# A change to a kernel

A Trainium2 kernel in raw Bass. Each change is traced through the code before it is run; then its result is given, and at the end why.

## The inputs

From the reference program:

~~~python
D_MODEL = 1024
BATCH = 1
SEQ = 2048
DEPTH = 1
DEC_BATCH = 8
DEC_SEQ = 1
PAST_LEN = 8192
PAGE_SIZE = 128
MIX_WIDTH = D_MODEL
ATT_WIDTH = MIX_WIDTH // 2
SSM_WIDTH = MIX_WIDTH - ATT_WIDTH
HEAD_DIM = 64
N_ATT_HEADS = ATT_WIDTH // HEAD_DIM
SSM_GROUP_CH = 16
N_SSM_GROUPS = SSM_WIDTH // SSM_GROUP_CH
SSM_STATE = 64
IN_WIDTH = 3 * ATT_WIDTH + SSM_WIDTH
D_FF = 2816
CONV_W = 3
Q_BLOCK = 128
RMS_EPS = 1e-6
DT_MIN = 1e-3
DT_MAX = 1e-1
SB_BIAS_INIT = -6.0
kernel_name = "hymba_stickbreak_s5_convffn_step"
~~~

The reference program's inputs, by name, type and shape:

~~~text
x_prompt: float32 [1, 2048, 1024]
x_sample: float32 [8, 1, 1024]
cache_k: float32 [1, 640, 128, 8, 64]
cache_v: float32 [1, 640, 128, 8, 64]
state_ssm_re: float32 [1, 8, 32, 64]
state_ssm_im: float32 [1, 8, 32, 64]
state_ffn_conv: float32 [1, 8, 2, 2816]
page_table: int32 [8, 64]
g_pre_mix: float32 [1, 1024]
w_in: float32 [1, 1024, 2048]
sb_bias: float32 [1, 8]
g_att_out: float32 [1, 512]
lam_re: float32 [1, 32, 64]
lam_im: float32 [1, 32, 64]
log_dt: float32 [1, 32]
b_re: float32 [1, 32, 64, 16]
b_im: float32 [1, 32, 64, 16]
c_re: float32 [1, 32, 16, 64]
c_im: float32 [1, 32, 16, 64]
d_skip: float32 [1, 32, 16]
w_glu: float32 [1, 512, 512]
g_ssm_out: float32 [1, 512]
w_out: float32 [1, 1024, 1024]
g_post_mix: float32 [1, 1024]
g_pre_ffn: float32 [1, 1024]
w_gate: float32 [1, 1024, 2816]
w_up: float32 [1, 1024, 2816]
conv_w: float32 [1, 3, 2816]
conv_b: float32 [1, 2816]
w_down: float32 [1, 2816, 1024]
g_post_ffn: float32 [1, 1024]
~~~

## The kernel

This version passes the check below. Parts that the changes do not touch are left out, as marked.

~~~python
import math
from contextlib import ExitStack
import concourse.bass as bass
from concourse import mybir
F32 = mybir.dt.float32
F32R = mybir.dt.float32r
I32 = mybir.dt.int32
ALU = mybir.AluOpType
ACT = mybir.ActivationFunctionType
AX = mybir.AxisListType
P = 128
D = 1024
KD = D // P
T = 2048
NS = 8
NT = T + NS
H, HD = 8, 64
AW = H * HD
QT = AW // P
G, GC, NP = 32, 16, 64
PAIRS = G // 2
# ... lines 22 to 26 left out
NPG = 64
CH = 512
# ... lines 29 to 42 left out
    def sb(self, name, shape, dt=F32):
        return self.ctx.enter_context(self.nc.sbuf_tensor(f"{self.name}_{name}", shape, dt))
# ... lines 45 to 48 left out
    def sem(self, name):
        self.signals.append(self.nc.alloc_semaphore(name=f"{self.name}_{name}"))
        return self.signals[-1]
# ... lines 52 to 65 left out
def project_qku(nc, A, keep, xh, xl):
    with ExitStack() as ctx:
# ... lines 68 to 81 left out
        bank = m.ps("bank", [P, 8, CH])
# ... lines 83 to 94 left out
        consts, waited = m.sem("consts"), m.sem("waited")
# ... lines 96 to 112 left out
        with nc.Block() as block:
# ... lines 114 to 151 left out
            def _(pool):
                pool.memset(ident[:], 0.0).then_inc(consts, 1)
                pool.memset(mhalf[:], -0.5).then_inc(consts, 1)
                pool.memset(eps[:], EPS).then_inc(consts, 1)
                pool.wait_ge(consts, 3)
                pool.affine_select(out=ident[:], in_=ident[:], compare_op=ALU.not_equal, fill=1.0, base=0,
                                   pattern=[[-1, P]], channel_multiplier=1).then_inc(consts, 1)
# ... lines 159 to 166 left out
            def _(act):
# ... lines 168 to 173 left out
                def high(t):
                    _, n, cols = place(t)
                    act.wait_ge(gained, t + 1)
                    act.activation(xh[:, :, cols], xg[:, t % 2, :, 0:n], ACT.Copy).then_inc(x_hi, 1)
                def split(x, i):
                    act.wait_ge(w_loaded[x], i * 16 + 16)
                    act.activation(wh[x][:], w[x][:], ACT.Copy).then_inc(w_hi[x], 1)
                def first_copy(x, r):
# ... lines 182 to 184 left out
                    if x == "q":
                        act.activation(qu_sb[:, o:o + n], bank[:, first, 0:n], ACT.Copy, scale=HD ** -0.5).then_inc(qk_evac, 1)
                    else:
# ... lines 188 to 190 left out
                        act.activation(k_sb[:, o:o + n], bank[:, second, 0:n], ACT.Copy).then_inc(qk_evac, 1)
                def sample_copy(i, n, after=0):
                    act.wait_ge(s_made, i * 3 + n + 1 + after)
                    act.activation(s_rows[:, n % 2, :], bank[:, S_BANK, sample_cols(n)], ACT.Copy).then_inc(s_copied, 1)
                act.wait_ge(consts, 4)
# ... lines 196 to 215 left out
                def out_copy(x, sb, i, first, stored, dram, scale):
                    sample_copy(i, first // PER)
                    act.wait_ge(stored, i * 16)
                    for tc in range(PER):
                        o, n = chunk(tc)
                        act.wait_ge(chunk_ready, i * 15 + first + tc + 1)
                        act.activation(sb[:, o:o + n], bank[:, tc, 0:n], ACT.Copy, scale=scale).then_inc(qk_evac, 1)
# ... lines 223 to 255 left out
            def _(dve):
# ... lines 257 to 274 left out
                def split(x, i):
                    dve.wait_ge(w_hi[x], i + 1)
                    dve.tensor_tensor(wl[x][:], w[x][:], wh[x][:].bitcast(F32), ALU.subtract).then_inc(w_lo[x], 1)
                norm(0)
                norm(1)
                dve.wait_ge(consts, 4)
# ... lines 281 to 321 left out
            def _(pe):
                pe.wait_ge(consts, 4)
# ... lines 324 to 342 left out
                def sample_part(x, n):
                    for k in range(KD):
                        q = k % GRP
                        mm = pe.matmul(bank[q * QUAD:(q + 1) * QUAD, S_BANK, sample_cols(n)], xs[:, k, :], w[x][:, k, :],
                                       start=(k < GRP), stop=(k >= KD - GRP), skip_group_check=True)
# ... lines 348 to 442 left out
def project_v(nc, A, keep, xh, xl, pre):
    with ExitStack() as ctx:
# ... lines 445 to 448 left out
        v_bank = m.ps("bank", [P, 4, AW])
        bank = m.ps("bank_pre", [P, 3, CH])
# ... lines 451 to 462 left out
        with nc.Block() as block:
# ... lines 464 to 503 left out
            def _(act):
                for k in range(KD):
                    act.wait_ge(w_loaded[k], 16)
                    act.activation(wvh[:, k, :], wv[:, k % WS, :], ACT.Copy).then_inc(w_hi, 1)
                for t in range(TILES):
# ... lines 509 to 512 left out
                    act.activation(vtok[0:n, t % VS, :], v_bank[0:n, t % 4, :], ACT.Copy).then_inc(v_copied, 1)
# ... lines 514 to 517 left out
            def _(dve):
                for k in range(KD):
                    dve.wait_ge(w_hi, k + 1)
                    dve.tensor_tensor(wvl[:, k, :], wv[:, k % WS, :], wvh[:, k, :].bitcast(F32), ALU.subtract).then_inc(w_lo, 1)
# ... lines 522 to 530 left out
                def cmul(out_re, out_im, a_re, a_im, b_re, b_im, t0, t1, t2, t3):
# ... lines 532 to 535 left out
                    free(tt(out_re, t0, t1, ALU.subtract))
                    chain(tt(out_im, t2, t3, ALU.add))
                dve.wait_ge(params, 48)
                dve.tensor_copy(raw[:, 2, :].rearrange("a (t p) -> a t p", t=2), ldt[:, :, None].to_broadcast([PAIRS, 2, NP])
# ... lines 540 to 576 left out
                for a, n in ((1, 1), (2, 2), (4, 4)):
                    by = [pw[:, r, a, :][:, None, :].to_broadcast([P, n, PAIRS]) for r in range(2)]
# ... lines 579 to 593 left out
                chain(tt(s(13), s(10), s(11), ALU.subtract))
# ... lines 595 to 598 left out
                wide = lambda x: x[:, :, None].to_broadcast([P, PAIRS, GC])
                cmul(bb[:, 0], bb[:, 1], b_raw[:, 0], b_raw[:, 1], wide(s(14)), wide(s(15)), *small)
                def over_steps(out, x, y, px, py, n, op, negate):
                    half = PAIRS // 2
                    by_t = lambda z: z[:, :, None, :].to_broadcast([P, half, n, GC])
                    by_c = lambda z: z.rearrange("p t a -> p a t")[:, :, :, None].to_broadcast([P, half, n, GC])
# ... lines 605 to 608 left out
                    if negate:
                        chain(stt(out, tmp[:, 0, 0:size], -1.0, tmp[:, 1, 0:size], ALU.mult, ALU.subtract))
# ... lines 611 to 613 left out
                for z in range(2):
# ... lines 615 to 617 left out
                    over_steps(flat(0), cT[:, 0, pa], cT[:, 1, pa], powers[0], powers[1], n, ALU.subtract, False)
# ... lines 619 to 650 left out
def stage_ssm(nc, A, keep, pre):
    with ExitStack() as ctx:
# ... lines 653 to 675 left out
        bank = m.ps("bank2", [P, 8, CH])
# ... lines 677 to 687 left out
        with nc.Block() as block:
# ... lines 689 to 726 left out
            def _(act):
                for j in range(8):
                    act.wait_ge(w_ready, j + 1)
                    act.activation(W[:, 8 * (j // 2) + j % 2:8 * (j // 2) + 8:2, :], bank[0:GC, j % 2, :].rearrange("p (g q) -> p g q", g=4),
                                   ACT.Copy).then_inc(w_copied, 1)
                for n in range(8):
                    act.wait_ge(bl_turned, n + 1)
                    act.activation(BLT[:, n // 4, 4 * (n % 4):4 * (n % 4) + 4, :],
                                   bank[:, 2 + n % 2, :].rearrange("p (a q) -> p a q", a=4), ACT.Copy).then_inc(bl_copied, 1)
# ... lines 736 to 739 left out
            def _(dve):
# ... lines 741 to 749 left out
                def cmul(out_re, out_im, a_re, a_im, b_re, b_im, t0, t1, t2, t3):
# ... lines 751 to 754 left out
                    free(tt(out_re, t0, t1, ALU.subtract))
                    chain(tt(out_im, t2, t3, ALU.add))
                n = L + 1
                def over_steps(out, x, y, px, py, n, op, negate):
                    by_t = lambda z: z[:, :, None, :].to_broadcast([P, PAIRS, n, GC])
                    by_c = lambda z: z.rearrange("p t a -> p a t")[:, :, :, None].to_broadcast([P, PAIRS, n, GC])
# ... lines 761 to 764 left out
                    if negate:
                        chain(stt(out, tmp[:, 0, 0:size], -1.0, tmp[:, 1, 0:size], ALU.mult, ALU.subtract))
# ... lines 767 to 769 left out
                over_steps(fl(0), bb[:, 0], bb[:, 1], pwd[:, 0, 1:n, :], pwd[:, 1, 1:n, :], L, ALU.subtract, False)
                over_steps(fl(1), bb[:, 0], bb[:, 1], pwd[:, 1, 1:n, :], pwd[:, 0, 1:n, :], L, ALU.add, False)
                dve.nop().then_inc(bl_ready, 1)
                chain(tt(dw, ident[0:GC, 0:GC][:, None, :].to_broadcast([GC, G, GC]),
                         dT[:, :, None].to_broadcast([GC, G, GC]), ALU.mult))
# ... lines 775 to 783 left out
                while step < NC:
                    by = [s(4 + r)[:, 0:LOW, None].to_broadcast([P, LOW, step]) for r in range(2)]
# ... lines 786 to 803 left out
                for a in range(PAIRS):
# ... lines 805 to 818 left out
                    tt(r_(2), r_(2), r_(3), ALU.subtract).then_inc(scan_steps, 1)
                    decay = rho8[:, a:a + 1].to_broadcast([P, NC])
# ... lines 821 to 831 left out
                    tt(Hs[:, 0, a, 1:NC + 1], r_(4), r_(5), ALU.subtract).then_inc(h_ready, 1)
# ... lines 833 to 835 left out
                lb = [pw[:, r, 1, :][:, :, None].to_broadcast([P, PAIRS, NS]) for r in range(2)]
# ... lines 837 to 918 left out
BP = 3
# ... lines 920 to 925 left out
def stage_attention(nc, A, keep):
    U = units()
    NU = len(U)
    FIRST = {c: U.index((c, 4 * c + 3)) for c in range(NCH)}
    LAST = {c: U.index((c, 0)) for c in range(NCH)}
    def cols(u):
        c, j = U[u]
# ... lines 933 to 938 stand in the diff
        m = Stage(nc, ctx, "att")
        ident = keep["ident"]
        NX, NW, NZ = 4, 4, 5
        row_last, row, row_next = (m.sb(n, [1, NPG], I32) for n in ("row_last", "row", "row_next"))
        table = m.sb("table", [1, NS, NPG], I32)
        qf, kf = m.sb("qf", [P, NCH, CH]), m.sb("kf", [P, NCH, CH])
        qhh, qlb, khl, kh1 = (m.sb(n, [P, T], F32R) for n in ("qhh", "qlb", "khl", "kh1"))
        vh = m.sb("vh", [P, T // P, HD])
        X = m.sb("X", [P, NX, CH])
        Wt = m.sb("Wt", [P, NW, CH])
# ... lines 949 to 961 stand in the diff
        qsT = m.sb("qsT", [P, QT, NS + 1])
        q_wide = m.sb("q_wide", [P, AW])
        qrep = m.sb("qrep", [P, QT, P])
        z_s, x_s, w_s = (m.sb(n, [P, H, NPG]) for n in ("z_s", "x_s", "w_s"))
        table_in = x_s[0:1].bitcast(I32)
        R = m.sb("R", [P, H, NPG + 1])
        heads = m.sb("heads", [P, AW])
        own = m.sb("own", [P, AW])
        att_s = m.sb("att_s", [P, QT, NS])
        bank = m.ps("bank3", [P, 8, CH])
        O_B, S_B = NZ, 7
        row_loaded, waited = m.sem("row_loaded"), m.sem("waited")
        table_loaded, table_ready = m.sem("table_loaded"), m.sem("table_ready")
        loaded, consts, wide_set = m.sem("loaded3"), m.sem("consts3"), m.sem("wide_set")
        bias_now_ready = m.sem("bias_now_ready")
        bias_rounded, bias_cut, bias_ready, b_filled = (m.sem(n) for n in ("bias_rounded", "bias_cut", "bias_ready", "b_filled"))
        q_padded, q_spread, q_turned, q_copied = (m.sem(n) for n in ("q_padded", "q_spread", "q_turned", "q_copied"))
# ... lines 979 to 984 stand in the diff
        k_loaded, v_loaded = m.sems("k_loaded", KSLOTS), m.sems("v_loaded", VSLOTS)
        spare_loaded = m.sems("spare_loaded", SPARE)
        k_used, k_summed, v_used = m.sem("k_used"), m.sem("k_summed"), m.sem("v_used")
        zb_s, x_s_ready, e_s, l_s, sp_s, r_s, sum_s, logw_s, w_s_ready = (
            m.sem(n) for n in ("zb_s", "x_s_ready", "e_s", "l_s", "sp_s", "r_s", "sum_s", "logw_s", "w_s_ready"))
        own_ready, col_ready, col_copied, att_stored = (m.sem(n) for n in ("own_ready", "col_ready", "col_copied", "att_stored"))
# ... lines 991 to 1000 left out
        def rounds(eng, body):
            body(0, range(NU), True, False, False)
            with eng.Fori(1, H - 1) as b:
                body(b, range(NU), False, False, False)
            body(H - 1, range(NU), False, True, False)
            body(H, range(LAGS), False, False, True)
# ... lines 1007 to 1009 left out
        def behind(b, s, n, first, rest):
            if s >= n:
                return (None, None) if rest else (b, s - n)
            return (None, None) if first else (b - 1, NU + s - n)
        def units_to(b, u, n, first):
            return None if first and u < n else b * NU + u - n + 1
        def start_qk(eng, b, c):
            i = NCH - 1 - c
            for x, src in ((qf, "qT"), (kf, "kT")):
                for half in range(2):
                    eng.dma_start(x[half * HD:(half + 1) * HD, i, :], A[src][bass.ds(b * HD, HD), c * CH:(c + 1) * CH]
# ... lines 1021 to 1026 left out
        with nc.Block() as block:
            @block.sync
            def _(sp):
                sp.dma_start(table_in, A["page_table"][:, :].rearrange("(o b) r -> o b r", o=1)).then_inc(table_loaded, 16)
                sp.dma_start(bias_all[:], A["sb_bias"].to_broadcast([P, H])).then_inc(loaded, 16)
# ... lines 1032 to 1041 left out
                def load_v_head(b, c):
                    if not (isinstance(b, int) and b == 0):
                        sp.wait_ge(av_done, (b - 1) * NU + LAST[c] + 1)
                        sp.nop().then_inc(waited, 1)
                    v = A["v_prompt"][0, 0].rearrange("(n p) h d -> p n (h d)", p=P)
                    sp.dma_start(vh[:, 4 * c:4 * c + 4, :], v[:, 4 * c:4 * c + 4, bass.ds(b * HD, HD)]).then_inc(v_piece[c], 16)
# ... lines 1048 to 1069 left out
                def round_(b, first, last):
# ... lines 1071 to 1075 left out
                    for n in range(NKK):
# ... lines 1077 to 1079 left out
                        elif not last:
# ... lines 1081 to 1095 left out
                with sp.Fori(1, H - 1) as b:
                    round_(b, False, False)
                round_(H - 1, False, True)
                for n in range(VSLOTS + KSLOTS, VSLOTS + SPARE):
                    load_v_spare(row, n, (qk_lo, H * 2 * NCH))
                for n in range(VSLOTS + SPARE, NKK):
                    load_v(row, n, (v_used, (H - 1) * NKK + n - VSLOTS + 1))
                sp.wait_ge(col_copied, NS)
                sp.dma_start(A["attT"].rearrange("(j p) n -> p j n", p=P)[:, :, T:NT], att_s[:]).then_inc(att_stored, 16)
                sp.wait_ge(att_stored, 16)
                for k in range(2):
                    sp.wait_ge(o_stored[k], 16 * H * 2)
            @block.gpsimd
# ... lines 1109 to 1124 stand in the diff
                sel(out=fillm[:], in_=fillm[:], compare_op=ALU.is_gt, fill=MASKED, base=0, pattern=[[1, P]],
                    channel_multiplier=-1).then_inc(consts, 1)
                pool.wait_ge(consts, 8)
                def sums_round(b):
                    for u in range(NU):
                        o, x = cols(u), X[:, u % NX, :]
                        if U[u][1] == 0:
                            continue
                        old, new = S[:, (u - 1) % 2, :], S[:, u % 2, :]
# ... lines 1134 to 1144 stand in the diff
            def _(act):
                act.add_instruction(mybir.InstLoadActFuncSet(name=nc.get_next_instruction_name(),
                                                             act_func_set_id=EXP_LN_SET, ins=[], outs=[]))
                start_qk(act, 0, NCH - 1)
                act.wait_ge(loaded, 32)
                act.activation(bias_part[:, 0, :], bias_all[:], ACT.Copy).then_inc(bias_rounded, 1)
                for n in range(1, BP):
                    act.wait_ge(bias_cut, n)
                    act.activation(bias_part[:, n, :], bias_left[:], ACT.Copy).then_inc(bias_rounded, 1)
                def split(b, c):
                    i = NCH - 1 - c
                    cs = slice(c * CH, (c + 1) * CH)
                    act.wait_ge(qk_loaded[i], 64 * (b + 1))
                    if not (isinstance(b, int) and b == 0):
                        act.wait_ge(z_ready, (b - 1) * NU + LAST[c] + 1)
                    act.activation(qhh[:, cs], qf[:, i, :], ACT.Copy).then_inc(qk_hi, 1)
# ... lines 1161 to 1169 stand in the diff
                    act.activation(q_wide[:], bank[:, S_B, :], ACT.Copy).then_inc(q_copied, 1)
                for c in (3, 2):
                    split(0, c)
                copy_queries(0)
                def round_(b, steps, first, last, rest):
                    for s in steps:
                        if not rest:
                            for at in splits(b, s, first, last):
                                split(*at)
                        if not rest:
                            x = X[:, s % NX, cols(s):]
                            act.wait_ge(z_ready, b * NU + s + 1)
                            if not first or s >= NX:
                                act.wait_ge(logw_ready, units_to(b, s, NX, first))
                                act.wait_ge(s_part, b * SUMS[-1] + (SUMS[s - NX] if s >= NX else SUMS[NU + s - NX] - SUMS[-1]))
# ... lines 1185 to 1190 stand in the diff
                            if not first or u >= NW:
                                act.wait_ge(av_done, units_to(r, u, NW, first))
                            act.activation(Wt[:, u % NW, cols(u):], bank[:, u % NZ, cols(u):], ACT.Exp).then_inc(w_ready, 1)
                        r, u = behind(b, s, LAG + 2, first, rest)
                        if u is not None and U[u][1] == 0:
                            c = U[u][0]
                            chunks = NCH - c
                            act.wait_ge(av_done, r * NU + u + 1)
                            act.wait_ge(o_copied, r * NCH + chunks - 1)
                            act.activation(o_odd[:], bank[HD:P, O_B + c % 2, :], ACT.Copy).then_inc(odd_copied, 1)
                        r, u = behind(b, s, LAG + 3, first, rest)
                        if u is not None and U[u][1] == 0:
                            c = U[u][0]
                            act.wait_ge(o_copied, r * NCH + NCH - c)
                            act.dma_start(A["attT"][bass.ds(r * HD, HD), c * CH:(c + 1) * CH], o_sb[:, c % 2, :]
# ... lines 1206 to 1211 left out
                        if s == Q_AT + 1 and not last and not rest:
# ... lines 1213 to 1220 left out
            def _(dve):
# ... lines 1222 to 1225 left out
                dve.wait_ge(consts, 8)
                for g in range(VG):
                    rows = slice(g * QUAD, (g + 1) * QUAD)
                    dve.tensor_copy(heads[rows, :].rearrange("p (h d) -> p h d", h=H),
                                    ident[rows, g * QUAD:g * QUAD + H][:, :, None].to_broadcast([QUAD, H, HD])).then_inc(heads_set, 1)
                for n in range(BP - 1):
                    dve.wait_ge(bias_rounded, n + 1)
                    tt(bias_left[:], (bias_left if n else bias_all)[:], bias_part[:, n, :].bitcast(F32), ALU.subtract).then_inc(bias_cut, 1)
                dve.wait_ge(bias_rounded, BP)
                for n in range(BP):
                    pick = ident[:, HD + n:HD + n + 1]
                    if n == 0:
                        ts(bias_rows[:], bias_part[:, n, :].bitcast(F32), pick, None, ALU.mult).then_inc(bias_ready, 1)
                    else:
                        dve.wait_ge(bias_ready, n)
                        stt(bias_rows[:], bias_part[:, n, :].bitcast(F32), pick, bias_rows[:], ALU.mult, ALU.add).then_inc(bias_ready, 1)
# ... lines 1242 to 1245 left out
                def keep_sequence(b):
                    dve.wait_ge(col_ready, b + 1)
                    tt(att_s[:, :, bass.ds(b, 1)], bank[:, S_B, 0:QT][:, :, None], one[:, None, :].to_broadcast([P, QT, 1]), ALU.mult
                       ).then_inc(col_copied, 1)
                def spread_queries(b):
                    dve.wait_ge(q_turned, b)
                    dve.tensor_copy(qrep[:], qsT[:, :, bass.ds(b, 1)].to_broadcast([P, QT, P])).then_inc(q_spread, 1)
                def set_bias(b):
                    dve.wait_ge(bias_ready, BP)
                    dve.wait_ge(b_filled, b * NCH)
                    dve.tensor_copy(bias_now[:], bias_rows[:, bass.ds(b, 1)]).then_inc(bias_now_ready, 1)
                def split(b, c):
                    i = NCH - 1 - c
                    cs, low = slice(c * CH, (c + 1) * CH), slice(HD, P)
                    dve.wait_ge(qk_hi, b * 3 * NCH + 3 * i + 3)
                    tt(qlb[0:HD, cs], qf[0:HD, i, :], qhh[0:HD, cs].bitcast(F32), ALU.subtract).then_inc(qk_lo, 1)
                    tt(khl[low, cs], kf[low, i, :], khl[low, cs].bitcast(F32), ALU.subtract).then_inc(qk_lo, 1)
# ... lines 1263 to 1266 left out
                def round_(b, steps, first, last, rest):
                    for s in steps:
                        if not rest:
                            for at in splits(b, s, first, last):
                                split(*at)
                        def softplus():
                            r, u = behind(b, s, 1, first, rest)
                            if u is None:
                                return
                            x, z = X[:, u % NX, cols(u):], bank[:, u % NZ, cols(u):]
                            dve.wait_ge(l_ready, r * NU + u + 1)
                            stt(x, x, LN_TOP, z, ALU.min, ALU.max).then_inc(sp_ready, 1)
                        if s == BIAS_AT and not rest and not last:
                            set_bias(b + 1)
                        if s == 0 or not rest:
                            softplus()
                        r, u = behind(b, s, LAG + 2, first, rest)
                        if u is not None and U[u][1] == 0:
# ... lines 1285 to 1292 left out
                            tt(o_sb[:, c % 2, alone:], bank[0:HD, O_B + c % 2, alone:], o_odd[:, alone:], ALU.add).then_inc(o_copied, 1)
                        if rest:
                            continue
                        if s < NKK:
# ... lines 1297 to 1305 left out
                            tt(pr, Kr[:, kk % KSLOTS], q_wide[:, None, :].to_broadcast([P, PP, AW]), ALU.mult
# ... lines 1307 to 1310 left out
                            dve.tensor_reduce(z_s[:, :, kk * PP:(kk + 1) * PP].rearrange("p h r -> p r h"),
                                              prod[:, kk % 2, :].rearrange("p (k h d) -> p k h d", k=PP, h=H), AX.X, ALU.add
# ... lines 1313 to 1317 left out
                        if s == K_END:
                            dve.wait_ge(k_summed, (b + 1) * NKK)
                            tt(z_s[:], z_s[:], bias_all[:, :, None].to_broadcast([P, H, NPG]), ALU.add).then_inc(zb_s, 1)
# ... lines 1321 to 1323 left out
                        if s == K_END + 2:
# ... lines 1325 to 1327 left out
                            for h in range(H):
                                dve.tensor_tensor_scan(R[:, h, 1:], one[:].to_broadcast([P, NPG]), x_s[:, h, :], 0.0,
# ... lines 1330 to 1332 left out
                        if s == K_END + 5:
                            dve.wait_ge(sum_s, b + 1)
                            tt(z_s[:], bank[:, S_B, :].rearrange("p (h r) -> p h r", h=H), z_s[:], ALU.add).then_inc(logw_s, 1)
# ... lines 1336 to 1339 left out
            def _(pe):
                pe.wait_ge(consts, 8)
                def samples_v(b, n, last_seq=False):
# ... lines 1343 to 1353 left out
                    for i in (n - 1, n):
                        for k in range(PP):
                            g = (i % 2) * PP + k
                            page = spare_page(i, k) if spare else Vr[:, i % VSLOTS, k, :]
                            mm = pe.matmul(bank[g * QUAD:g * QUAD + H, S_B, :], w_s[:, :, i * PP + k], page,
                                           start=(n == 1), stop=(n == NKK - 1), skip_group_check=True)
# ... lines 1360 to 1371 left out
                turn_queries(0)
                def round_(b, steps, first, last_head, rest):
                    for s in steps:
                        if not rest:
                            c, j = U[s]
                            o = cols(s)
                            if c == NCH - 1 and j % 4 == 3:
# ... lines 1379 to 1385 stand in the diff
                                mm = pe.matmul(bank[:, s % NZ, o:], key[:, j * P:(j + 1) * P], part[:, c * CH + o:(c + 1) * CH],
                                               start=(q == 0), stop=(q == 1))
                                if q == 0 and diag(s):
                                    pe.matmul(bank[:, s % NZ, o:o + P], ident[:], fillm[:], start=False, stop=False,
                                              skip_group_check=True)
                            mm.then_inc(z_ready, 1)
                        r, u = behind(b, s, LAG, first, rest)
                        if u is not None:
                            c, j = U[u]
                            o = cols(u)
                            pe.wait_ge(sp_ready, r * NU + u + 1)
# ... lines 1397 to 1403 stand in the diff
                            last.then_inc(logw_ready, 1)
                        r, u = behind(b, s, LAG + 1, first, rest)
                        if u is not None and u % 2 == 1:
                            c, j = U[u]
                            if first_unit(u - 1):
                                n = NCH - 1 - c
                                if not first or n > 1:
# ... lines 1411 to 1413 left out
                            pe.wait_ge(w_ready, r * NU + u + 1)
                            for half, v in ((0, u - 1), (1, u)):
                                o = cols(v)
                                pe.matmul(bank[half * HD:(half + 1) * HD, O_B + c % 2, o:], vh[:, U[v][1], :], Wt[:, v % NW, o:],
                                          start=first_unit(u - 1), stop=(j == 0), skip_group_check=True).then_inc(av_done, 1)
                        if rest:
                            continue
                        if s == K_END + 4:
                            pe.wait_ge(r_s, (b + 1) * H)
# ... lines 1423 to 1425 left out
                            pe.matmul(bank[:, S_B, :].rearrange("p (h r) -> p h r", h=H), negones[:], R[:, :, 0:NPG],
# ... lines 1427 to 1438 left out
def stage_mix(nc, A, keep):
    with ExitStack() as outer:
        mo = Stage(nc, outer, "mix")
        ident, mhalf, eps = keep["ident"], keep["mhalf"], keep["eps"]
        bank = mo.ps("bank", [P, 8, CH])
        woh, wol = mo.sb("woh", [P, KD, D], F32R), mo.sb("wol", [P, KD, D], F32R)
        gm = mo.sb("gm", [P, KD])
        with ExitStack() as ctx:
# ... lines 1447 to 1461 left out
            with nc.Block() as block:
# ... lines 1463 to 1509 left out
                def _(act):
                    def z_high(tc):
# ... lines 1512 to 1515 left out
                        act.activation(zh[:, tc % 2, :, 0:n], zT[:, :, o:o + n], ACT.Copy).then_inc(z_hi, 1)
                    for k in range(QT):
                        act.wait_ge(wg_loaded[k], 16)
                        act.activation(wgh[:, k, :], wg[:, k, :], ACT.Copy).then_inc(wg_hi, 1)
                        act.wait_ge(z0_loaded[k], 16)
                        act.activation(zh[:, 0, k, :], zT[:, k, 0:CH], ACT.Copy).then_inc(z0_hi, 1)
                    i = 0
                    for tc in range(NCH + 1):
# ... lines 1524 to 1526 left out
                        for co in range(QT):
# ... lines 1528 to 1531 left out
                            if tc < NCH and co % 2 == 1:
                                k = i // 2
                                act.wait_ge(wo_scaled, k + 1)
                                act.activation(woh[:, k, :], wo[:, k % 2, :], ACT.Copy).then_inc(wo_hi, 1)
                            i += 1
                @block.vector
                def _(dve):
                    def z_low(tc):
                        o, n = chunk(tc)
                        dve.wait_ge(z_hi, tc)
                        dve.tensor_tensor(zl[:, tc % 2, :, 0:n], zT[:, :, o:o + n], zh[:, tc % 2, :, 0:n].bitcast(F32), ALU.subtract
                                          ).then_inc(z_lo, 1)
                    for k in range(QT):
                        dve.wait_ge(wg_hi, k + 1)
                        dve.tensor_tensor(wgl[:, k, :], wg[:, k, :], wgh[:, k, :].bitcast(F32), ALU.subtract).then_inc(wg_lo, 1)
                        dve.wait_ge(z0_hi, k + 1)
                        dve.tensor_tensor(zl[:, 0, k, :], zT[:, k, 0:CH], zh[:, 0, k, :].bitcast(F32), ALU.subtract).then_inc(z0_lo, 1)
                    i = 0
                    for tc in range(NCH + 1):
# ... lines 1551 to 1553 left out
                        for co in range(QT):
# ... lines 1555 to 1567 left out
                            if tc < NCH and co % 2 == 1:
                                k = i // 2
                                dve.wait_ge(wo_hi, k + 1)
                                dve.tensor_tensor(wol[:, k, :], wo[:, k % 2, :], woh[:, k, :].bitcast(F32), ALU.subtract).then_inc(wo_lo, 1)
                            i += 1
                    dve.wait_ge(wo_lo, KD)
        with ExitStack() as ctx:
# ... lines 1575 to 1584 left out
            one = m.sb("one", [P, 1])
# ... lines 1586 to 1611 left out
            with nc.Block() as block:
                @block.sync
                def _(sp):
# ... lines 1615 to 1636 left out
                    sp.dma_start(gpost[:], A["g_post_mix"].to_broadcast([P, D])).then_inc(g_loaded, 16)
# ... lines 1638 to 1652 left out
                def _(pool):
                    pool.memset(one[:], 1.0).then_inc(one_set, 1)
                    def norm(t, s, ready, summed, out, mean, width, done):
# ... lines 1656 to 1658 left out
                        pool.tensor_tensor(v[:, out:out + width], v[:, mean:mean + width],
                                           eps[0:n, :].to_broadcast([n, width]), ALU.add).then_inc(summed, 1)
                        pool.wait_ge(summed, t + 1)
                        pool.tensor_tensor(v[:, out:out + width], v[:, out:out + width],
                                           mhalf[0:n, :].to_broadcast([n, width]), ALU.pow).then_inc(done, 1)
# ... lines 1664 to 1680 left out
                def _(act):
                    def prepare(t, s):
# ... lines 1683 to 1686 left out
                        act.activation(sq[:, :, 0:n], mix[:, s, :, 0:n], ACT.Square, scale=AW ** -0.5).then_inc(squared, 1)
                        if at_least(t, 2):
                            act.wait_ge(mixed, (t - 1) * 2)
                        act.activation(mixh[:, s, :, 0:n], mix[:, s, :, 0:n], ACT.Copy).then_inc(mix_hi, 1)
                    prepare(0, 0)
                    def tile(t, s):
# ... lines 1693 to 1699 left out
                        for j in range(2):
                            act.activation(y[0:n, s, j * CH:(j + 1) * CH], bank[0:n, j, :], ACT.Copy, scale=st[0:n, s, 2:3]
# ... lines 1702 to 1705 left out
                        act.activation(junk[0:n, :], y[0:n, s, :], ACT.Square, scale=D ** -0.5, accum_out=st[0:n, s, 4:5]
# ... lines 1707 to 1709 left out
                        act.activation(junk[0:n, :], y[0:n, s, :], ACT.Square, scale=D ** -0.5, accum_out=st[0:n, s, 6:7]
# ... lines 1711 to 1713 left out
                def _(dve):
                    stt, tt = dve.scalar_tensor_tensor, dve.tensor_tensor
                    def prepare(t, s):
# ... lines 1717 to 1721 left out
                        tt(mixl[:, s, :, 0:n], mix[:, s, :, 0:n], mixh[:, s, :, 0:n].bitcast(F32), ALU.subtract).then_inc(mix_lo, 1)
                    def copy_sums(t, s):
                        n = rows(t)
                        dve.wait_ge(sums_ready, t + 1)
                        tt(st[0:n, s, 0:2], bank[0:n, 7, 0:2], one[0:n, :].to_broadcast([n, 2]), ALU.mult).then_inc(sums_copied, 1)
                    def gain(t, s):
# ... lines 1728 to 1731 left out
                        tt(xt[:, s, :, 0:n], bank[:, 4:6, :].rearrange("p b (j t) -> p (b j) t", t=P)[:, :, 0:n],
                           gpre[:, :, None].to_broadcast([P, KD, n]), ALU.mult).then_inc(xt_ready, 1)
# ... lines 1734 to 1800 left out
def stage_ffn(nc, A, keep):
    with ExitStack() as ctx:
# ... lines 1803 to 1829 left out
        bank = m.ps("bank", [P, 8, CH])
# ... lines 1831 to 1881 left out
        with nc.Block() as block:
            @block.sync
            def _(sp):
# ... lines 1885 to 1895 left out
                def sample_down_rows(f):
# ... lines 1897 to 1900 left out
                    elif f < FT - 2:
# ... lines 1902 to 1993 left out
            def _(pool):
# ... lines 1995 to 1998 left out
                pool.dma_start(gpost[:], A["g_post_ffn"].to_broadcast([P, D])).then_inc(g_loaded, 16)
# ... lines 2000 to 2025 left out
            def _(pe):
# ... lines 2027 to 2030 left out
                def one_block(b, last):
# ... lines 2032 to 2045 left out
                    def sample_channels(f):
# ... lines 2047 to 2055 left out
                        for j in range(2) if f == 0 else (None,):
                            cols = slice(0, 2 * P) if j is None else slice(j * P, (j + 1) * P)
                            for k in range(KD):
                                q = k % GRP
                                mm = pe.matmul(bank[q * QUAD:(q + 1) * QUAD, S_B + f % 2, cols], xs[:, k, :],
                                               wf[:, :, k, :] if j is None else w0_s[j][:, k, :],
                                               start=(k < GRP), stop=(k >= KD - GRP), skip_group_check=True)
# ... lines 2063 to 2140 left out
            def _(act):
                for r, x in ((0, A["state_ffn_conv"][0].rearrange("b w f -> (b w) f")), (TAP, A["conv_w"][0]), (BIAS, A["conv_b"])):
                    act.dma_start(rows[r:r + x.shape[0], :], x).then_inc(rows_loaded, 16)
                def split(j, n):
                    act.wait_ge(w_loaded[j], n * 16 + 16)
                    act.activation(wh[:, j], wf[:, j], ACT.Copy).then_inc(w_hi[j], 1)
                def split_down(b, f):
                    act.wait_ge(wd_loaded[f % 2], wd_count(b, f))
                    act.wait_ge(wd_used, b * FT + max(f - 1, 0))
                    act.activation(wdh[:, f % 2, :], wdf[:, f % 2, :], ACT.Copy).then_inc(wd_hi, 1)
                def split_x(b, k):
                    slot = k % 4 if isinstance(b, int) and b == 0 else k % 2
                    act.wait_ge(x_loaded[slot], x_count(b, k))
                    act.activation(xh[:, k, :], x_slot[slot], ACT.Copy).then_inc(x_hi, 1)
# ... lines 2155 to 2163 left out
                def one_block(b, last):
                    def gate(f, s, g, end):
# ... lines 2166 to 2175 left out
                        act.activation(gbuf[:, s, CW - 1:], bank[:, G_B + s, :], ACT.Copy).then_inc(gate_copied, 1)
# ... lines 2177 to 2196 left out
                    if last:
# ... lines 2198 to 2200 left out
                        act.activation(conv[0:2 * QUAD, 0, :], bank[2 * QUAD:P, SD_B, :], ACT.Copy).then_inc(sd_upper, 1)
                    for f in range(2, FT):
# ... lines 2203 to 2205 left out
                        if f == X_AT and last:
                            act.wait_ge(sd_summed, 1)
                            for c in range(2):
                                act.activation(y_s[:, c, :], conv[c * QUAD:c * QUAD + NS, 1, :], ACT.Copy).then_inc(sd_placed, 1)
                            act.wait_ge(sd_placed, 2)
                            act.activation(xf[0:NS], y_s, ACT.Square, scale=D ** -0.5, accum_out=st[0:NS, TB, 0:1]).then_inc(s_squared, 1)
# ... lines 2212 to 2228 left out
            def _(dve):
                ts, tt, stt = dve.tensor_scalar, dve.tensor_tensor, dve.scalar_tensor_tensor
                def split(j, n):
                    dve.wait_ge(w_hi[j], n + 1)
                    tt(wl[:, j], wf[:, j], wh[:, j].bitcast(F32), ALU.subtract).then_inc(w_lo[j], 1)
                def split_down(b, f):
                    dve.wait_ge(wd_hi, b * FT + f + 1)
                    tt(wdl[:, f % 2, :], wdf[:, f % 2, :], wdh[:, f % 2, :].bitcast(F32), ALU.subtract).then_inc(wd_lo, 1)
                def split_x(b, k):
                    slot = k % 4 if isinstance(b, int) and b == 0 else k % 2
                    dve.wait_ge(x_hi, b * KD + k + 1)
                    tt(xl[:, k, :], x_slot[slot], xh[:, k, :].bitcast(F32), ALU.subtract).then_inc(x_lo, 1)
# ... lines 2241 to 2250 left out
                def one_block(b, last):
                    def taps(f, s, g, end):
# ... lines 2253 to 2296 left out
                        tt(one(hl), c, one(hh).bitcast(F32), ALU.subtract).then_inc(hl_ready, 1)
# ... lines 2298 to 2316 left out
                def scale(b, t):
# ... lines 2318 to 2373 left out
~~~

## The check

Each version is built for the chip and then run in the instruction-level simulator with its race detector on. The run must end, and the outputs must be finite and agree with the reference within bounds. A version can fail by a data race, a semaphore race, a deadlock, NaN or inf, wrong values, a read of memory that it has not written, or a refusal by the build. The simulator fills memory that was never written with NaN and refuses most reads of bytes that still belong to an earlier tile. The race detector takes semaphore waits and drains, with what follows from them, as order. Queue order serves between TensorE's matmuls and transposes, except in the row-tile case below; on another engine it does not order a compute instruction's write after an earlier compute instruction's read, whatever the distance. It also counts as data races, when nothing orders them, two engines on one PSUM bank and 32-partition quadrant, reads included; two matmuls from different row tiles of one tiling mode into one bank and quadrant; and two Pool instructions in which different Q7 cores both read or both write the same 16 partitions, the cores being counted from each operand's start partition. A wait on an engine's compute instruction covers its earlier compute instructions. Most reads of SBUF or PSUM bytes last written under another tensor's name are refused, padding included.

## Change 1, to the kernel above

~~~diff
--- before.py
+++ after.py
@@ -933,6 +933,7 @@
         return max(0, P * j - CH * c)
     diag = lambda u: U[u][1] >= 4 * U[u][0]
     first_unit = lambda u: u in FIRST.values()
+    CUT = [u for u in range(NU) if not diag(u)][1::2]
     steps = lambda u: 0 if U[u][1] == 0 else 1 if not diag(u) or cols(u) + P == CH else 2
     SUMS = [sum(steps(v) for v in range(u + 1)) for u in range(NU)]
     with ExitStack() as ctx:
@@ -949,13 +950,14 @@
         S = m.sb("S", [P, 2, CH])
         o_sb = m.sb("o_sb", [HD, 2, CH])
         o_odd = m.sb("o_odd", [HD, CH])
+        S_hi, S_lo = m.sb("S_hi", [P, CH], F32R), m.sb("S_lo", [P, CH], F32R)
         bias_all, bias_left = m.sb("bias_all", [P, H]), m.sb("bias_left", [P, H])
-        bias_part, bias_rows = m.sb("bias_part", [P, BP, H], F32R), m.sb("bias_rows", [P, H])
+        bias_part, bias_rows = S_hi[:, 0:BP * H].rearrange("p (n h) -> p n h", n=BP), m.sb("bias_rows", [P, H])
         bias_now = m.sb("bias_now", [P, 1])
-        wide = m.sb("wide", [P, CH])
         negtri, negones = m.sb("negtri", [P, P]), m.sb("negones", [P, P])
+        ones_r = m.sb("ones_r", [P, P], F32R)
         one = m.sb("one", [P, 1])
-        zero, fillm = m.sb("zero", [P, P]), m.sb("fillm", [P, P])
+        fillm = m.sb("fillm", [P, P])
         Kr = m.sb("Kr", [P, KSLOTS, PP, AW])
         Vr = m.sb("Vr", [P, VSLOTS, PP, AW])
         prod = m.sb("prod", [P, 2, PP * AW])
@@ -979,6 +981,7 @@
         qk_loaded, v_piece = m.sems("qk_loaded", NCH), m.sems("v_piece", NCH)
         qk_hi, qk_lo = m.sem("qk_hi"), m.sem("qk_lo")
         z_ready, e_ready, l_ready, sp_ready = (m.sem(n) for n in ("z_ready", "e_ready", "l_ready", "sp_ready"))
+        sh_ready, sl_ready = m.sem("sh_ready"), m.sem("sl_ready")
         s_part, s_sum, logw_ready, w_ready, av_done = (m.sem(n) for n in ("s_part", "s_sum", "logw_ready", "w_ready", "av_done"))
         odd_copied, o_copied, o_stored = m.sem("odd_copied"), m.sem("o_copied"), m.sems("o_stored", 2)
         heads_set, alone_copied = m.sem("heads_set"), m.sem("alone_copied")
@@ -1109,16 +1112,15 @@
             def _(pool):
                 pool.memset(negtri[:], -1.0).then_inc(consts, 1)
                 pool.memset(negones[:], -1.0).then_inc(consts, 1)
-                pool.memset(zero[:], 0.0).then_inc(consts, 1)
+                pool.memset(ones_r[:].bitcast(F32), -1.0).then_inc(consts, 1)
                 pool.memset(fillm[:], 0.0).then_inc(consts, 1)
                 pool.memset(one[:], 1.0).then_inc(consts, 1)
                 pool.memset(R[:], 0.0).then_inc(consts, 1)
                 pool.memset(qsT[:, :, NS:], 0.0).then_inc(q_padded, 1)
                 pool.wait_ge(consts, 6)
-                pool.memset(wide[:], 1.0).then_inc(wide_set, 1)
+                pool.wait_ge(q_padded, 1)
+                pool.memset(kh1[HD:P, :].bitcast(F32), 1.0).then_inc(wide_set, 1)
                 pool.wait_ge(wide_set, 1)
-                pool.memset(kh1[HD:P, :].bitcast(F32), 1.0).then_inc(wide_set, 1)
-                pool.wait_ge(wide_set, 2)
                 sel = pool.affine_select
                 sel(out=negtri[:], in_=negtri[:], compare_op=ALU.is_ge, fill=0.0, base=0, pattern=[[-1, P]],
                     channel_multiplier=1).then_inc(consts, 1)
@@ -1134,11 +1136,15 @@
                         pool.wait_ge(logw_ready, b * NU + u)
                         pool.wait_ge(sp_ready, b * NU + u + 1)
                         if diag(u):
-                            pool.tensor_tensor(new[:, o:o + P], x[:, o:o + P], zero[:], ALU.add).then_inc(s_part, 1)
+                            pool.tensor_tensor(new[:, o:o + P], x[:, o:o + P], R[:, 0, 0:1].to_broadcast([P, P]), ALU.add).then_inc(s_part, 1)
                         if steps(u) == 2 or not diag(u):
                             r = o + P if diag(u) else 0
                             pool.wait_ge(s_part, b * SUMS[-1] + SUMS[u - 1])
                             pool.tensor_tensor(new[:, r:], old[:, r:], x[:, r:], ALU.add).then_inc(s_part, 1)
+                        if u + 1 in CUT:
+                            pool.wait_ge(sh_ready, b * len(CUT) + CUT.index(u + 1) + 1)
+                            pool.wait_ge(s_part, b * SUMS[-1] + SUMS[u])
+                            pool.tensor_tensor(S_lo[:], new[:], S_hi[:].bitcast(F32), ALU.subtract).then_inc(sl_ready, 1)
                 with pool.Fori(0, H) as b:
                     sums_round(b)
             @block.scalar
@@ -1161,9 +1167,9 @@
                     act.activation(khl[:, cs], kf[:, i, :], ACT.Copy).then_inc(qk_hi, 1)
                     act.activation(kh1[0:HD, cs], kf[0:HD, i, :], ACT.Copy).then_inc(qk_hi, 1)
                     if c == NCH - 1:
-                        act.wait_ge(wide_set, 2)
+                        act.wait_ge(wide_set, 1)
                         act.wait_ge(bias_now_ready, b + 1)
-                    act.activation(qlb[HD:P, cs], wide[HD:P, :], ACT.Copy, scale=bias_now[HD:P, :]).then_inc(b_filled, 1)
+                    act.activation(qlb[HD:P, cs], kh1[HD:P, cs].bitcast(F32), ACT.Copy, scale=bias_now[HD:P, :]).then_inc(b_filled, 1)
                 def copy_queries(b):
                     act.wait_ge(q_turned, b + 1)
                     act.wait_ge(k_used, b * NKK)
@@ -1185,6 +1191,12 @@
                             act.activation(x, bank[:, s % NZ, cols(s):], ACT.Exp).then_inc(e_ready, 1)
                             act.wait_ge(e_ready, b * NU + s + 1)
                             act.activation(x, x, ACT.Ln, bias=1.0).then_inc(l_ready, 1)
+                        if s - 1 in CUT and not rest:
+                            k = CUT.index(s - 1)
+                            act.wait_ge(s_part, b * SUMS[-1] + SUMS[s - 2])
+                            if k:
+                                act.wait_ge(logw_ready, b * NU + CUT[k - 1] + 1)
+                            act.activation(S_hi[:], S[:, (s - 2) % 2, :], ACT.Copy).then_inc(sh_ready, 1)
                         r, u = behind(b, s, LAG, first, rest)
                         if u is not None:
                             act.wait_ge(logw_ready, r * NU + u + 1)
@@ -1379,7 +1391,7 @@
                                 pe.wait_ge(qk_lo, b * 2 * NCH + 2 * (NCH - j // 4))
                                 pe.wait_ge(b_filled, b * NCH + NCH - j // 4)
                                 if s == 0 and first:
-                                    pe.wait_ge(wide_set, 2)
+                                    pe.wait_ge(wide_set, 1)
                             if not first or s >= NZ:
                                 pe.wait_ge(w_ready, units_to(b, s, NZ, first))
                             for q, (key, part) in enumerate(((khl, qhh), (kh1, qlb))):
@@ -1397,7 +1409,11 @@
                             last = pe.matmul(bank[:, u % NZ, o:], negtri[:], X[:, u % NX, o:], start=False, stop=True,
                                              skip_group_check=True)
                             o2 = o + P if diag(u) else o
-                            if o2 < CH:
+                            if u in CUT:
+                                pe.wait_ge(sl_ready, r * len(CUT) + CUT.index(u) + 1)
+                                pe.matmul(bank[:, u % NZ, :], ones_r[:], S_hi[:], start=False, stop=False, skip_group_check=True)
+                                last = pe.matmul(bank[:, u % NZ, :], ones_r[:], S_lo[:], start=False, stop=True, skip_group_check=True)
+                            elif o2 < CH:
                                 pe.wait_ge(s_part, r * SUMS[-1] + SUMS[u - 1])
                                 last = pe.matmul(bank[:, u % NZ, o2:], negones[:], S[:, (u - 1) % 2, o2:], start=False, stop=True,
                                                  skip_group_check=True)
~~~

### Trace

1. Hunks in order:
   - `CUT` is a list of unit indices.
   - `S_hi`, `S_lo` [P,512] F32R and `ones_r` [P,128] F32R are added. `bias_part` becomes a view of `S_hi[:, 0:24]`. `wide` and `zero` go.
   - Semaphores `sh_ready` and `sl_ready` are added.
   - Pool setup: memset of `ones_r` to -1, new wait on `q_padded`, one `wide_set` increment instead of two.
   - Pool sums: `R[:, 0, 0:1]` broadcast replaces `zero`; a subtract writes `S_lo`.
   - Act: bias fill reads `kh1[HD:P, cs]`; a Copy writes `S_hi`.
   - PE: `wide_set` wait is 1; CUT units use two F32R matmuls into bank `u % NZ`.

2. `CUT` by hand. `FIRST` and `LAST` put j from 4c+3 down to 0, and `chunks = NCH - c` puts c from 3 down to 0, so NU = 40. Diagonal units are 0-3, 16-19, 28-31 and 36-39. The others are 4-15, 20-27 and 32-35; every second one gives 5,7,9,11,13,15,21,23,25,27,33,35, which is 12 entries. All are odd, so the preceding sum is in S slot 0, and each predecessor (4, 6, ..., 14, 20, ...) has j of at least 1, so `continue` never skips it.

3. Counts. At u=4 Pool waits `sh_ready` >= 12b+1, increments `sl_ready`, and PE at unit 5 waits 12r+1. At u=14 (index 5) both are +6, at u=34 +12. Act runs at s=6,8,...,16,...,36, all below 40, so 12 increments a round. `SUMS[s-2]` equals Pool's `SUMS[u]`. Each semaphore has one incrementing engine.

4. Do stale bytes reach `S_hi`? Units 0 to 3 fill 384:512, then 256:, 128: and 0:, so slot 0 is full at unit 4. The same holds for 20 and 32. `s_part` at `SUMS[4]` orders the Act read after the write.

5. Can Pool overwrite slot 0 while Act reads it? Unit 6 writes slot 0 after `logw_ready` b·40+6; PE's unit 5 has waited `sl_ready`, behind `sh_ready`. After unit 15, which Pool skips, unit 16 writes slot 0 at 384:512 behind `logw_ready` 16, the same chain. Unit 5 writes slot 1 behind `logw_ready` 5 for PE's read, and behind `s_part` `SUMS[4]` for Pool's own read of slot 1.

6. Can `S_hi` be rewritten too early? For k>0, `logw_ready` at `CUT[k-1]+1` covers the PE read, and through `sl_ready` the Pool read. For k=0 in a later round there is no such wait, but `s_part` b·SUMS[-1]+SUMS[4] needs Pool unit 4, which passed `logw_ready` b·40+4, beyond the last round's unit 35. `S_lo` is rewritten at u=6 after `logw_ready` 6, so after unit 5's matmuls.

7. Does PE lose an order by dropping the `s_part` wait? `sl_ready` is met after Pool saw both `sh_ready` and `s_part` at `SUMS[u]`, so both operands are complete. CUT units have o=0, so full-width outputs match `o2 = 0` before. The bank already holds z with its bits set, and start=False adds. N=512 fp32 fills one bank exactly.

8. Does the bias alias clash? DVE reads `bias_part` up to `bias_ready` 3; `set_bias` waits for that, and Act's first split waits `bias_now_ready` 1 before any `S_hi` Copy at s=6. The later `set_bias` reads `bias_rows` only. 3·8 = 24 elements fit, all under the name `S_hi`.

9. Pool setup. `consts` 6 counts negtri, negones, ones_r, fillm, one and R; `qsT` goes to `q_padded`. The kh1 memset starts at partition 64, so cores 0-3 write partitions that cores 4-7 wrote before; both waits cover every earlier memset. `wide_set` 1 holds the selects back, and the two selects bring `consts` to 8. All printed waits on `wide_set` now ask for 1.

10. Replacement constants. R column 0 is memset to 0, and the printed scan writes `R[:, h, 1:]`, so column 0 remains zero and its bytes are disjoint. `kh1[HD:P]` stays 1.0, since Act rewrites only `kh1[0:HD]`; scaling by `bias_now` gives the old value. `split` for c=3 comes first and carries the `wide_set` wait.

11. Does the new Act wait close a cycle? At s=6 Act waits for Pool unit 4, which needs `sp_ready` 5 (DVE step 5, from Act step 4) and `logw_ready` 4 (PE step 3+LAG). LAG's line is left out.
   - With LAG 3, that is PE step 6, whose z waits for w of unit 1, made at Act step 4. PE step 5's value matmuls cover unit 1, also from Act step 4. No cycle.
   - At s=8, logw of unit 5 is at PE step 8; z8 needs w of unit 3 from Act step 6, and step 7's value matmuls need the same one; `sl_ready` 1 follows Act step 6. No cycle.
   - At s=36, logw of 33 is at PE step 36, needing w of 31 from Act step 34. The same holds.
   - LAG 1 or 2 only brings logw earlier. LAG 4 would close a cycle: PE step 7 would wait for w of unit 2 from Act step 6, behind the new Copy. But at LAG 4 Act's step s would also wait `logw_ready` for unit s-4 from PE's same step, leaving `NX = 4` no slack. That is unlikely but not excluded by printed lines.

12. Does the Pool wait stall others? Pool at u=4 waits for Act step 6, which needs z6, issued before PE's logw of unit 5 for any LAG of at least 1, and `s_part` `SUMS[2]`, already given. DVE waits on nothing new.

13. Values. `S_hi` is S rounded, `S_lo` the remainder rounded, each times -1. The split is the one already used for qhh/qlb, so the loss is near fp32 rounding. Results stay finite.

14. Legality. `S_lo` is a Pool tensor_tensor over SBUF only, as GpSimd requires; the Trainium skill does not say whether its F32R output has a limit. The `ones_r` memset through `bitcast(F32)` has the form of kh1's. Space: +4096+512-2048-512-96 = +1952 bytes per partition; slot counts are left out, so no total can be formed.

15. Weighing: no fault follows from printed lines. The riskiest access is Act's rewriting of `S_hi` against PE's reads, closed by `act.wait_ge(logw_ready, b * NU + CUT[k - 1] + 1)` and, for k=0, by the `s_part` chain. What remains is the unseen LAG and the space. A pass is expected.

Verdict before the run: it passes the check (chance of passing: 79 in 100).

### Result

The version passed the check. It also gave the right result on a Trainium2 chip.

## Why change 1 passed

A near version failed with a data race:

~~~text
RaceCondition: Serialization hazard (Pool instruction with Q7 core 4 writing SBUF partitions 64-79 then Pool instruction with Q7 core 0 writing SBUF partitions 64-79): the earlier instruction is Pool instruction #59 and engine Pool is only synchronized with Pool instructions through #58 when the current instruction issues; two Q7 cores both reading, or both writing, the same 16 SBUF partitions at the same time can corrupt data and hang the Pool engine (seen on trn2 hardware). Make the Pool engine wait for the earlier instruction's completion before it issues the current one.
Earlier instruction:
[cut]
~~~

From that version to this one:

~~~diff
--- before.py
+++ after.py
@@ -1119,4 +1119,5 @@
                 pool.memset(qsT[:, :, NS:], 0.0).then_inc(q_padded, 1)
                 pool.wait_ge(consts, 6)
+                pool.wait_ge(q_padded, 1)
                 pool.memset(kh1[HD:P, :].bitcast(F32), 1.0).then_inc(wide_set, 1)
                 pool.wait_ge(wide_set, 1)
~~~

The easiest place to break was the Pool setup. `pool.memset(qsT[:, :, NS:], 0.0)` starts at partition 0, so Q7 core 4 writes partitions 64-79. `pool.memset(kh1[HD:P, :].bitcast(F32), 1.0)` starts at partition 64, so core 0 writes 64-79. The bytes differ, but two cores write the same 16 partitions.

The rule, from the check and the message: in such a pair, Pool must wait for the earlier instruction's completion before it issues the later one. The Trainium skill's GPSIMD page agrees that consecutive Pool instructions are no barrier between cores.

`pool.wait_ge(consts, 6)` covers the six memsets before `qsT`, which increments `q_padded` instead. The near version lacked `pool.wait_ge(q_padded, 1)`, the only differing line. Its message has Pool synchronized through #58 while #59 is outstanding; likely #59 is the `qsT` memset and the current instruction the `kh1` memset.

In the kernel before the change, `pool.memset(wide[:], 1.0)` stood between them, followed by `pool.wait_ge(wide_set, 1)`, which also covered the earlier `qsT` memset. The change removes `wide`, and with it that cover; the new wait restores it.

Elsewhere `S_hi` holds by `logw_ready` at `CUT[k - 1] + 1` and by the `s_part` chain for the first cut of a round.

The trace in hindsight. Step 9 decided the real risk: it listed the six `consts` memsets, put `qsT` on `q_padded`, saw that a start at partition 64 puts cores 0-3 on partitions that cores 4-7 wrote, and closed it with both waits. Step 15 named the `S_hi` rewrite as riskiest instead; the near version's run shows the Pool memset was one line from failing.

Step 11 rested on the unprinted LAG, and step 14 left space open because slot counts are left out. The pass settles that this version has no deadlock, fits, and that its F32R Pool output is accepted by the build; the separate chip run gave the right result.

To carry over. When a change deletes a Pool instruction together with its wait, list which earlier Pool instructions that wait covered, and check that a following Pool write starting at another partition still waits for each of them, whichever semaphore each one increments.
